# A change to a kernel

A Trainium2 kernel in raw Bass. Each change is traced through the code before it is run; then its result is given, and at the end why.

## The inputs

From the reference program:

~~~python
D_MODEL = 1024
BATCH = 1
SEQ = 1024
DEPTH = 2
DEC_BATCH = 8
DEC_SEQ = 1
PAST_LEN = 8192
PAGE_SIZE = 128
D_LRU = D_MODEL // 2
LRU_HEADS = 8
LRU_HD = D_LRU // LRU_HEADS
LRU_C = 8.0
CONV_W = 4
RET_HEADS = 4
RET_DK = D_MODEL // 16
RET_DV = 2 * RET_DK
D_RET = RET_HEADS * RET_DV
ROPE_BASE = 10000.0
SSD_HD = 64
D_SSD = D_MODEL // 2
SSD_HEADS = D_SSD // SSD_HD
SSD_GROUPS = 2
SSD_DSTATE = 128
SSD_CONV_DIM = D_SSD + 2 * SSD_GROUPS * SSD_DSTATE
D_MIX = D_LRU + D_RET + D_SSD
IN_SIZES = (D_LRU, D_LRU, RET_HEADS * RET_DK, RET_HEADS * RET_DK, D_RET, D_RET, D_SSD, SSD_CONV_DIM, SSD_HEADS)
D_IN = 2 * D_LRU + 2 * RET_HEADS * RET_DK + 2 * D_RET + D_SSD + SSD_CONV_DIM + SSD_HEADS
CHUNK = 128
D_FF = 128 * ((8 * D_MODEL // 3 + 127) // 128)
FFN_CONV_W = 3
EPS = 1e-6
kernel_name = 'hybrid_lru_retention_ssd_convffn_step'
~~~

The reference program's inputs, by name, type and shape:

~~~text
x_prompt: float32 [1, 1024, 1024]
x_sample: float32 [8, 1, 1024]
state_lru_conv: float32 [2, 8, 3, 512]
state_lru_h: float32 [2, 8, 512]
state_ret: float32 [2, 8, 4, 64, 128]
state_ssd_conv: float32 [2, 8, 3, 1024]
state_ssd: float32 [2, 8, 8, 64, 128]
state_ffn_conv: float32 [2, 8, 2, 2816]
norm_mix_g: float32 [2, 1024]
w_in: float32 [2, 1024, 4104]
lru_conv_w: float32 [2, 4, 512]
lru_conv_b: float32 [2, 512]
lru_wr: float32 [2, 8, 64, 64]
lru_br: float32 [2, 512]
lru_wi: float32 [2, 8, 64, 64]
lru_bi: float32 [2, 512]
lru_lambda: float32 [2, 512]
ret_norm_g: float32 [2, 4, 128]
ssd_conv_w: float32 [2, 4, 1024]
ssd_conv_b: float32 [2, 1024]
ssd_dt_bias: float32 [2, 8]
ssd_a_log: float32 [2, 8]
ssd_d: float32 [2, 8]
ssd_norm_g: float32 [2, 512]
w_out: float32 [2, 1536, 1024]
norm_ffn_g: float32 [2, 1024]
ffn_w_up: float32 [2, 1024, 5632]
ffn_conv_w: float32 [2, 3, 2816]
ffn_conv_b: float32 [2, 2816]
ffn_w_down: float32 [2, 2816, 1024]
norm_final_g: float32 [1024]
~~~

## The kernel

This version passes the check below. Parts that the changes do not touch are left out, as marked.

~~~python
from contextlib import ExitStack
import numpy as np
import concourse.bass as bass
from concourse import mybir
ALU = mybir.AluOpType
ACT = mybir.ActivationFunctionType
F32 = mybir.dt.float32
F32R = mybir.dt.float32r
AX_X = mybir.AxisListType.X
P = 128
D_MODEL, SEQ, DEPTH, DEC = 1024, 1024, 2, 8
PAST_LEN = 8192
T = SEQ + DEC
NG = 3
TG = T // NG
# ... lines 16 to 31 left out
I1, I4, I6, I5, I2, I3, I7 = range(7)
FIRST_ENTRIES, PER_BLOCK, LAST_ENTRIES = 8, 18, 22
# ... lines 34 to 120 left out
ENTRIES = FIRST_ENTRIES + PER_BLOCK * LOOPED + LAST_ENTRIES
PIECES = FIRST_ENTRIES + 22 * LOOPED + 26
# ... lines 123 to 129 left out
        self.nc, self.ctx, self.before = nc, ctx, before
        self.sems, self.count, self.at, self.delta = {}, {}, {}, {}
        self.loops, self.turns = [], {}
    def sem(self, kind):
        if kind not in self.sems:
            self.sems[kind] = self.ctx.enter_context(self.nc.semaphore(kind))
        return self.sems[kind]
# ... lines 137 to 154 left out
    def after(self, kind, key=None):
        return self.sem(kind), self.value(kind, key)
class Line:
    def __init__(self, sg, kind):
        self.sg, self.kind, self.n = sg, kind, 0
# ... lines 160 to 185 left out
def build(nc, io, ctx, before):
    sg = Signals(nc, ctx, before)
# ... lines 188 to 193 left out
    y_hi = sb("y_hi", [P, 2, T], F32R)
    with nc.sbuf_tensor("sb_panel4", [P, 4, H], F32) as panel4:
        pass
    y_lo = sb("y_lo", [P, 2, T], F32R)
    rstd = sb("rstd", [P, T])
    raw = sb("raw", [P, 2, T + 3])
# ... lines 200 to 226 left out
    fpt = sb("fpt", [P, 2, T])
# ... lines 228 to 261 left out
    def g3(ap):
        return ap.rearrange("p (g n) -> p g n", g=NG)
    def cols(c):
        return slice(c * CHUNK, (c + 1) * CHUNK)
    def gc(g):
        return slice(g * TG, (g + 1) * TG)
# ... lines 268 to 275 left out
    def Y(u):
        if u == 4:
            return h_hi[:, KD - 2:KD, :], h_lo[:, KD - 2:KD, :]
        return y_hi[:], y_lo[:]
# ... lines 280 to 282 left out
    ta, tb = tab[:, n0], tab[:, n1]
# ... lines 284 to 287 left out
    def plain_bank(n):
        return ps[:, 4:7, :] if n % 2 == 0 else ps[:, 0:3, :]
# ... lines 290 to 302 left out
        sem, n = sg.sem(f"f_raw{f % 3}"), 16 * (f // 3 + 1)
# ... lines 304 to 306 left out
    STEPS = {"f_hi": (ENTRIES, FIRST_ENTRIES, PER_BLOCK), "f_lo": (ENTRIES, FIRST_ENTRIES, PER_BLOCK),
             "f_done": (PIECES, FIRST_ENTRIES, 22), "f_sum": (8 * FB - 8, 0, 8), "f_ev": (14 * FB - 10, 4, 14),
             "f_copy": (2 * FB - 2, 0, 2), "f_gate": (2 * FB, 2, 2),
             "f_y": (2 * FB, 2, 2), "f_yhi": (2 * FB, 2, 2), "f_split": (2 * FB, 2, 2)}
    def seen(kind, layer, b, n, ahead=0):
        per, first, step = STEPS[kind]
        if b is None:
            return sg.sem(kind), layer * per + n
        n += first + ahead * step
        if isinstance(b, int):
            return sg.sem(kind), layer * per + (b * step + n)
        return sg.sem(kind), layer * per + b * step + n
# ... lines 319 to 332 left out
    def h_cols(t, k, g):
        at = (I1 if k < 4 else I2) * 4 * H + (k % 4) * H
        if g == 0:
            return flat(t)[:, at:at + TG]
        if g == 2:
            return flat(t)[:, at + 4 * H + 2 * TG - H:at + 5 * H]
        step = 4 * H - TG
        return flat(t)[:, at + TG:at + TG + 2 * step].rearrange("p (a n) -> p a n", a=2)[:, :, 0:TG // 2]
# ... lines 341 to 343 left out
    y2_hi = p_hi[:, I7].rearrange("p k n -> p (k n)").rearrange("p (j n) -> p j n", j=2)
    y2_lo = p_lo[:, I7].rearrange("p k n -> p (k n)").rearrange("p (j n) -> p j n", j=2)
# ... lines 346 to 350 left out
    fourths = [panel4[:, k, :] for k in range(4)]
    def Yf(last):
        return (y2_hi, y2_lo) if last else (y_hi[:], y_lo[:])
# ... lines 354 to 633 left out
    def _(pool):
        pool.wait_ge(*sg.after("ones_ready"))
        pool.nop().then_inc(sg.sem("w_split_done"), FREE)
# ... lines 637 to 641 left out
        with pool.Fori(0, DEPTH) as layer, sg.loop("layer", DEPTH, layer):
# ... lines 643 to 686 left out
            for e in range(FIRST_ENTRIES):
# ... lines 688 to 703 left out
            pool.wait_ge(*seen("f_done", layer, LOOPED, turn(19)))
            split_half(0, 0, 2)
            pool.wait_ge(*seen("f_done", layer, LOOPED, turn(20)))
            split_half(0, 1, 3).then_inc(sg.sem("w_split_done"), 1)
            pool.wait_ge(*seen("f_done", layer, LOOPED, turn(21)))
            split_half(1, 0, 4).then_inc(sg.sem("w_split_done"), 1)
    @block.tensor
    def _(pe):
        mm = nc.tensor.matmul
        behind = []
        def weights_done():
            if behind:
                q, r = behind.pop()
                pe.wait_ge(*sg.after("p_ready", r))
                pe.nop().then_inc(sg.sem(f"w_used{q}"), 1)
# ... lines 719 to 722 left out
        def three_wide(o, wh, wl, ah, al, first, last):
            for g in range(NG):
                ins = three(o[:, g, 0:TG], wh, wl, ah[:, gc(g)], al[:, gc(g)], first, last)
            return ins
        def bank(r):
            if r >= NB:
                pe.wait_ge(*sg.after(f"p_free{r % NB}", r - NB))
            return ps[:, r % NB, 0:TG]
# ... lines 731 to 763 left out
        def first_out_pieces(u, pieces):
# ... lines 765 to 769 left out
            for k in range(2):
                if k == 0:
                    pe.wait_ge(*sg.after("y_hi", (u, 2)))
                pe.wait_ge(*sg.after("y_hi", (u, k)))
# ... lines 774 to 931 left out
        def gates(u, n):
# ... lines 933 to 943 left out
            for q in range(2):
                h = slice(64 * q, 64 * q + 64)
                ins = mm(ps[:, b0 + q, 0:TG], gate_w[h, j, :], pt[h, XC[u] + j, gc(g)], start=True, stop=True)
# ... lines 947 to 951 left out
        with pe.Fori(0, DEPTH) as layer, sg.loop("layer", DEPTH, layer):
# ... lines 953 to 1039 left out
            def product(b, bank0, e, panel):
# ... lines 1041 to 1043 left out
                for kk in range(4):
                    w = slice(kk * P, (kk + 1) * P)
                    for g in range(2):
                        n = slice(HG * g, HG * g + HG)
                        ins = three(ps[:, bank0 + g, 0:HG], wh[:, w], wl[:, w], p_hi[:, panel, kk, n],
                                    p_lo[:, panel, kk, n], kk == 0, kk == 3)
                ins.then_inc(sg.sem("f_done"), 1)
            def plain_tile(j):
                o = plain_bank(j)
                if j >= 2:
                    pe.wait_ge(*seen("f_ev", layer, None, j - 1))
                for k in range(KD):
# ... lines 1056 to 1058 left out
                    if j == 0:
                        pe.wait_ge(*sg.after("pn_lo", ("h", k)))
                    w = slice(k % 4 * P, k % 4 * P + P)
                    for g in range(NG):
                        og = o[:, g, 0:TG].rearrange("p (a n) -> p a n", a=2) if g == 1 else o[:, g, 0:TG]
# ... lines 1064 to 1066 left out
                    if k % 4 == 3:
                        ins.then_inc(sg.sem("f_done"), 1)
                    if j == 1 and k == 3:
                        spread_rstd("ffn")
            def up_pair(b, pair):
                e, n = 7 * pair, 7 * pair
                pe.wait_ge(*seen("f_ev", layer, b, 5 if pair else -1))
                product(b, P1_BANK[pair], e, I1)
                if pair:
                    pe.wait_ge(*seen("f_ev", layer, b, 4))
                else:
                    pe.wait_ge(*d_freed(layer, b, -1))
                    pe.wait_ge(*sg.after("pn_lo", (I7, 3)))
                product(b, P5_BANK[pair], e + 1, I5)
                if pair:
                    pe.wait_ge(*seen("f_ev", layer, b, 6))
                else:
                    pe.wait_ge(*seen("f_ev", layer, b, 0))
                    pe.wait_ge(*d_freed(layer, b, 0))
                product(b, P2_BANK, e + 2, I2)
                if pair:
                    pe.wait_ge(*seen("f_ev", layer, b, 7))
                product(b, P6_BANK, e + 3, I6)
                pe.wait_ge(*seen("f_copy", layer, b, pair + 1))
                product(b, P1_BANK[pair], e + 4, I7)
                pe.wait_ge(*seen("f_ev", layer, b, n + 1))
                product(b, P2_BANK, e + 5, I3)
                pe.wait_ge(*seen("f_ev", layer, b, n + 2))
                if pair == 0:
                    pe.wait_ge(*sg.after("pn_lo", (I4, 3)))
                product(b, P6_BANK, e + 6, I4)
            def down_piece(b, p, e, at, ys):
                if p < 2:
                    pe.wait_ge(*seen("f_ev", layer, b, 13 + p))
# ... lines 1101 to 1108 left out
                ins.then_inc(sg.sem("f_done"), 1)
# ... lines 1110 to 1116 left out
            with pe.Fori(0, LOOPED) as b, sg.loop("ffn", LOOPED, b):
                up_pair(b, 0)
                up_pair(b, 1)
                pe.wait_ge(*seen("f_split", layer, b, 0))
# ... lines 1121 to 1126 left out
            pe.wait_ge(*seen("f_split", layer, LOOPED, 0))
            for p in range(KD):
                if p == 4:
                    pe.wait_ge(*seen("f_split", layer, LOOPED, 2))
# ... lines 1131 to 1154 left out
    def _(act):
        af = nc.scalar.activation
# ... lines 1157 to 1163 left out
        def part(m, g, key):
            af(h_hi[:, m, :], x[:, m, :], ACT.Identity, scale=gain(m, g)).then_inc(*sg.on("h_hi", (key, m)))
        def refresh(m, g, key):
            square(m, key)
            if m == KD - 2:
                act.wait_ge(sg.sem("f_done"), layer * PIECES + PIECES)
# ... lines 1170 to 1193 left out
        def tap_s(u, j):
# ... lines 1195 to 1199 left out
            af(tile, raw[:, j % 2, 3:T + 3], ACT.Identity, bias=A("ssd_b", t),
               scale=A("ssd_w", 4 * t + 3)).then_inc(*sg.on("tap", (u, j)))
        def tap_l(u, j):
            t = 2 * u + j
            act.wait_ge(*sg.after(f"raw_loaded{j}", (u, j)))
            af(pt[:, XC[u] + j, :], raw[:, j, 3:T + 3], ACT.Identity, bias=A("lru_b", t),
# ... lines 1206 to 1240 left out
        def copy_vg(u, c):
# ... lines 1242 to 1244 left out
            af(vg(c), ps[:, 7, :], ACT.Identity).then_inc(*sg.on("vg_ready", (u, c)))
        def widen_values(u):
            act.wait_ge(*sg.after("rope_done", u))
            act.wait_ge(*values_ready(u))
            for h in range(2):
                wide = raw[:, 1, 0:1024].rearrange("p (b h n) -> p b h n", b=DEC, h=2)[:, :, h, :]
                ins = af(wide, xt(u)[:, h, d].unsqueeze(2).to_broadcast([P, DEC, 64]), ACT.Identity)
# ... lines 1252 to 1260 left out
        def tail(u):
# ... lines 1262 to 1282 left out
            for j in range(2):
                ins = af(yh[:, j, d], ps[:, r % NB, 8 * j:8 * j + 8], ACT.Identity, scale=g[:, j:j + 1])
            ins.then_inc(*sg.on("y_hi", (u, 2)))
            for j in range(2):
                act.wait_ge(*sg.after("turned", (u, j)))
                af(yh[:, j, 0:SEQ].rearrange("p (a n) -> p a n", a=2), ps[:, 4 + 2 * j:6 + 2 * j, :], ACT.Identity,
                   scale=g[:, j:j + 1]).then_inc(*sg.on("y_hi", (u, j)))
                if u == 4 and j == 0:
                    next_mask()
        def next_mask():
            for h in range(2):
                q = slice(64 * h, 64 * h + 64)
                ins = af(qm[q, 128 * h:128 * h + 128], C("qdec", 128, 128)[q], ACT.Identity)
# ... lines 1296 to 1300 left out
        af(w_hi[:, 0, :], w_raw[:, 0, :], ACT.Identity).then_inc(*sg.on("first_hi", 0))
        act.wait_ge(*sg.after("gains_loaded"))
        for m in range(KD):
            if m == 5:
                act.wait_ge(sg.sem("w_raw1"), 16)
                af(w_hi[:, 1, :], w_raw[:, 1, :], ACT.Identity).then_inc(*sg.on("first_hi", 1))
# ... lines 1307 to 1310 left out
        with act.Fori(0, DEPTH) as layer, sg.loop("layer", DEPTH, layer):
# ... lines 1312 to 1316 left out
            af(gf[:], gains[:, bass.ds((layer * 2 + 1) * KD, KD)], ACT.Identity).then_inc(*sg.on("gf_ready"))
# ... lines 1318 to 1320 left out
            af(g3(ev[:, 0, :]), ps[:, 4:7, 0:TG], ACT.Identity).then_inc(*sg.on("t0_free"))
            act.wait_ge(*sg.after("t1_ready"))
            af(g3(ev[:, 1, :]), ps[:, 0:3, 0:TG], ACT.Identity).then_inc(*sg.on("t1_free"))
            root("mix")
            act.wait_ge(*sg.after("dt_done"))
            for g, (_, n) in enumerate(DT):
                q = slice(32 * g, 32 * g + 8)
                ins = af(dtT[q, 0:n], ps[q, 3, 0:n], ACT.Identity)
            ins.then_inc(*sg.on("dt_taken"))
            act.wait_ge(*sg.after("tok_spread", "mix"))
            af(rstd[:, 512:1024], ps[:, 3, :], ACT.Identity).then_inc(*sg.on("rstd_half"))
# ... lines 1332 to 1337 left out
            for u in range(2):
                if u == 1:
# ... lines 1340 to 1346 left out
                    af(tok[0:64, 3:5, 0:64], ps[0:64, 6, 0:128].rearrange("p (a n) -> p a n", a=2),
                       ACT.Identity).then_inc(*sg.on("cumT_ready"))
                    act.wait_ge(*sg.after("small_stored", (0, 1)))
                    act.wait_ge(*sg.after("y_split", 0))
                for j in range(2):
                    t = 2 * u + j
                    for g in range(NG):
# ... lines 1354 to 1356 left out
                        for q in range(2):
                            h, o = slice(64 * q, 64 * q + 64), slice(64 * (1 - q), 64 * (1 - q) + 64)
                            af(pt[h, RG[u] + j, gc(g)], ps[h, b0 + q, 0:TG], ACT.Sigmoid, bias=A("br", t)[h])
                            ins = af(pt[h, 4 + j, gc(g)], ps[o, b0 + q, 0:TG], ACT.Sigmoid, bias=A("bi", t)[o])
# ... lines 1361 to 1381 left out
                for j in range(2):
                    act.wait_ge(*sg.after("y_done", (u, j)))
                    af(y_hi[:, j, :], pt[:, 4 + j, :], ACT.Identity).then_inc(*sg.on("y_hi", (u, j)))
# ... lines 1385 to 1433 left out
            def hi_row(m):
                af(h_row(p_hi, m), x[:, m, :].rearrange("p (a n) -> p a n", a=2), ACT.Identity,
                   scale=gf[:, m:m + 1]).then_inc(*sg.on("pn_hi", ("h", m)))
            def hi_t(panel, kk, t):
                act.wait_ge(*sg.after("pn_t", (panel, kk)))
                if panel == I4:
                    act.wait_ge(*seen("f_done", layer, None, 7))
                af(p_hi[:, panel, kk, :], t, ACT.Identity).then_inc(*sg.on("pn_hi", (panel, kk)))
# ... lines 1442 to 1445 left out
            def hi(b, e, ahead=0):
                if b is not None or e > 2:
                    act.wait_ge(*seen("f_done", layer, b, turn(e - 3) if e > 2 else e - 2, ahead))
                elif e != 1:
                    act.wait_ge(sg.sem(f"w_used{e // 2}"), layer * PAIRS + PAIRS)
                pair, r = e // 7, e % 7
                n = 4 * pair
                if b is None:
                    if e % 2 == 0:
                        act.wait_ge(*f_loaded(layer, None, e // 2))
                    src = f_place(e // 2)[:, 512 * (e % 2):512 * (e % 2) + 512]
                elif e >= 14:
                    fd = 4 + (e - 14) // 2
                    if e % 2 == 0:
                        act.wait_ge(*f_loaded(layer, b, fd))
                    src = f_place(f_slot(b, fd))[:, 512 * (e % 2):512 * (e % 2) + 512]
                elif r == 1:
                    act.wait_ge(*seen("f_sum", layer, b, n + 1, ahead))
                    src = wsum[:]
                else:
                    fa, fb = pair_slots(pair)
                    ra, rb = f_place(f_slot(b, fa)), f_place(f_slot(b, fb))
                    if r == 0:
                        sem, v = f_loaded(layer, b, fa)
                        act.wait_ge(sem, v + 32 * ahead if ahead else v)
                    elif r in (3, 4, 5):
                        act.wait_ge(*seen("f_sum", layer, b, n + {3: 3, 4: 2, 5: 4}[r], ahead))
                    src = (rb if r in (4, 6) else ra)[:, 0:512] if r in (0, 3, 4) else (rb if r == 6 else ra)[:, 512:1024]
                af(w_place(w_hi, e if b is None else e + 2), src, ACT.Identity).then_inc(sg.sem("f_hi"), 1)
            def x_done(m):
                r = RING["out", 5, m, NG - 1] if m < 4 else RING["fin", m, NG - 1]
                act.wait_ge(*sg.after(f"p_free{r % NB}", r))
            act.wait_ge(*sg.after("gf_ready"))
            act.wait_ge(*sg.after("small_stored", (5, 1)))
            for m in range(KD):
                x_done(m)
                square_f(m)
                hi_row(m)
                if m == 5:
                    hi(None, 0)
                    hi(None, 1)
            hi(None, 2)
            def scale_t1(kk):
                act.wait_ge(*sg.after("pn_t", (I5, kk)))
                af(ta, ta, ACT.Identity, scale=gf[:, kk:kk + 1]).then_inc(*sg.on("pn_s", kk))
                act.wait_ge(*sg.after("pn_s", kk))
                hi_t(I5, kk, ta)
            def panels(kk):
                scale_t1(kk)
                hi_t(I6, kk, tb)
                hi_t(I7, kk, ta)
            def A_dyn(blk, j):
                base = COL["ffn_w"]
                out = []
                for k in range(3):
                    out.append(pick(par, base, blk, 6, 3 * j + k))
                out.append(pick(par, COL["ffn_b"], blk, 2, j))
                return out
            def copy_p1(b, pair, ahead=0):
                act.wait_ge(*seen("f_done", layer, b, 7 * pair + 1, ahead))
                act.wait_ge(*seen("f_ev", layer, b, 7 * pair - 1, ahead))
                if pair == 0:
                    act.wait_ge(*sg.after("pn_lo", (I7, 3)))
                af(g2(ta), pair_bank(P1_BANK[pair]), ACT.Identity).then_inc(sg.sem("f_copy"), 1)
            def tap(b, blk, tag, j):
                act.wait_ge(*seen("f_gate", layer, b, j + 1))
                wt = A_dyn(blk, j)
                af(fpt[:, j, :], raw[:, j, 2:T + 2], ACT.Identity, bias=wt[3],
                   scale=wt[2]).then_inc(*sg.on("ffn_tap", (tag, j)))
            def gelu(tag, j):
                act.wait_ge(*sg.after("ffn_conv", (tag, j)))
                af(fpt[:, j, :], fpt[:, j, :], ACT.Gelu_apprx_tanh).then_inc(*sg.on("ffn_gelu", (tag, j)))
            def y_part(b, yh, n, j):
                act.wait_ge(*seen("f_y", layer, b, n + j + 1))
                af(yh[:, j, :], raw[:, j, 2:T + 2], ACT.Identity).then_inc(sg.sem("f_yhi"), 1)
            def ys(b, yh, n):
                for j in range(2):
                    y_part(b, yh, n, j)
            def up_block(b, blk, tag):
                hi(b, 5)
                hi(b, 6)
                hi(b, 7)
                hi(b, 8)
                tap(b, blk, tag, 0)
                hi(b, 9)
                tap(b, blk, tag, 1)
                copy_p1(b, 1)
                hi(b, 10)
                hi(b, 11)
                gelu(tag, 0)
                hi(b, 12)
                hi(b, 13)
                gelu(tag, 1)
            def next_block(b):
                for e in range(3):
                    hi(b, e, 1)
                act.wait_ge(*seen("f_done", layer, b, 0, 1))
                ys(b, y_hi, 0)
                copy_p1(b, 0, 1)
                hi(b, 3, 1)
                hi(b, 4, 1)
            panels(0)
            hi(None, 3)
            root("ffn")
            panels(1)
            hi(None, 4)
            tap(None, 0, "first", 0)
            hi(None, 5)
            panels(2)
            hi(None, 6)
# ... lines 1556 to 1571 stand in the diff
            with act.Fori(0, LOOPED) as b, sg.loop("ffn", LOOPED, b):
                up_block(b, b + 1, "loop")
                for e in range(14, PER_BLOCK):
                    hi(b, e)
                next_block(b)
            up_block(LOOPED, FB - 1, "end")
            for e in (14, 15, 16):
                hi(LOOPED, e)
            ys(LOOPED, y2_hi, 0)
            hi(LOOPED, 17)
            hi(LOOPED, 18)
            def next_tile(m):
                act.wait_ge(*d_freed(layer, LOOPED, 5 + m))
                refresh(m, layer * 2 + 2, "next")
            next_tile(0)
            hi(LOOPED, 19)
            next_tile(1)
            next_tile(2)
            hi(LOOPED, 20)
            next_tile(3)
            hi(LOOPED, 21)
            for m in range(4, KD):
                next_tile(m)
        root("last")
    @block.vector
    def _(dve):
        v = nc.vector
        line = Line(sg, "dve_line")
        stt = v.scalar_tensor_tensor
        def add_square(m, key):
            dve.wait_ge(*sg.after("sq_tile", (key, m)))
            if m == 0:
                v.tensor_copy(rstd[:], ev[:, 0, :]).then_inc(*sg.on("sq_used", (key, 0)))
            else:
                dve.wait_ge(*sg.after("sq_used", (key, m - 1)))
                v.tensor_tensor(rstd[:], rstd[:], ev[:, m % 2, :], ALU.add).then_inc(*sg.on("sq_used", (key, m)))
        def refresh(m, g, key):
            add_square(m, key)
            part(m, g, key)
        def part(m, g, key):
            dve.wait_ge(*sg.after("h_hi", (key, m)))
            gp = gains[:, bass.ds(g * KD + m, 1)] if not isinstance(g, int) else gains[:, g * KD + m:g * KD + m + 1]
            stt(h_lo[:, m, :], x[:, m, :], gp, h_hi[:, m, :].bitcast(F32),
                ALU.mult, ALU.subtract).then_inc(sg.sem("h_split"), 1)
        def token_norm(key, sums):
            dve.wait_ge(*sg.after("tok_sum", key))
            v.tensor_scalar(rt[:, 0:NCH], sums[:, 0:NCH], 1.0 / D_MODEL, EPS, ALU.mult, ALU.add)
            v.tensor_scalar(rt[0:DEC, NCH:NCH + 1], sums[0:DEC, NCH:NCH + 1], 1.0 / D_MODEL, EPS, ALU.mult,
                            ALU.add).then_inc(*sg.on("tok_ms", key))
            dve.wait_ge(*sg.after("tok_root", key))
            v.reciprocal(rt[:], rt[:]).then_inc(*sg.on("tok_rstd", key))
        def take_rstd():
            dve.wait_ge(*sg.after("tok_spread", "mix"))
            v.tensor_copy(rstd[:, 0:512], ps[:, 7, :])
            dve.wait_ge(*sg.after("rstd_half"))
            v.tensor_copy(rstd[:, SEQ:T], ps[:, 4, 400:408]).then_inc(*sg.on("rstd_ready", "mix"))
            dve.wait_ge(*sg.after("rstd_ready", "mix"))
        def evict(p):
            r = RING[p]
            o = ps[:, r % NB, 0:TG]
            dve.wait_ge(*sg.after("p_ready", r))
            if p[0] == "in":
                _, i, g = p
                if i in DIRECT:
                    u, j = DIRECT[i]
                    if g == 0 and j == 0:
                        dve.wait_ge(*sg.after("turned", (u - 2, 1)))
                    into = xt(u)[:, j, gc(g)]
                else:
                    if g == 0:
                        dve.wait_ge(*sg.after(f"ev_stored{EV[i]}", SPILLED[SPILLED.index(i) - 2]))
                    into = ev[:, EV[i], gc(g)]
                v.tensor_tensor(into, o, rstd[:, gc(g)], ALU.mult).then_inc(*sg.on(f"p_free{r % NB}", r))
            else:
                mo, g = p[-2:]
                v.tensor_tensor(x[:, mo, gc(g)], o, x[:, mo, gc(g)], ALU.add).then_inc(*sg.on(f"p_free{r % NB}", r))
        def run(pieces):
            for p in pieces:
                evict(p)
        def conv(dst, src, w, prev, between=((), ())):
# ... lines 1652 to 1839 left out
        def tail(u):
# ... lines 1841 to 1873 left out
            dve.wait_ge(*sg.after("y_hi", (u, 2)))
# ... lines 1875 to 1882 left out
            for j in range(2):
                dve.wait_ge(*sg.after("y_hi", (u, j)))
                hi = yh[:, j, 0:SEQ].rearrange("p (a n) -> p a n", a=2)
                ins = stt(yl[:, j, 0:SEQ].rearrange("p (a n) -> p a n", a=2), ps[:, 4 + 2 * j:6 + 2 * j, :], g[:, j:j + 1],
                          hi.bitcast(F32), ALU.mult, ALU.subtract)
# ... lines 1888 to 1901 left out
        v.nop().then_inc(sg.sem("d_free"), M0)
        v.nop().then_inc(sg.sem("par_free"), FREE)
# ... lines 1904 to 1919 left out
        with dve.Fori(0, DEPTH) as layer, sg.loop("layer", DEPTH, layer):
# ... lines 1921 to 1923 left out
            v.nop().then_inc(*sg.on("sq_used", "mix"))
# ... lines 1925 to 1996 left out
            for u in range(2):
# ... lines 1998 to 2047 left out
                for j in range(2):
                    dve.wait_ge(*sg.after("y_hi", (u, j)))
                    ins = v.tensor_tensor(y_lo[:, j, :], pt[:, 4 + j, :], y_hi[:, j, :].bitcast(F32), ALU.subtract)
# ... lines 2051 to 2117 left out
            def lo_row(m):
                dve.wait_ge(*sg.after("pn_hi", ("h", m)))
                stt(h_row(p_lo, m), x[:, m, :].rearrange("p (a n) -> p a n", a=2), gp(m), h_row(p_hi, m).bitcast(F32),
                    ALU.mult, ALU.subtract).then_inc(*sg.on("pn_lo", ("h", m)))
            def lo_t(panel, kk, t):
                dve.wait_ge(*sg.after("pn_hi", (panel, kk)))
                v.tensor_tensor(p_lo[:, panel, kk, :], t, p_hi[:, panel, kk, :].bitcast(F32),
                                ALU.subtract).then_inc(*sg.on("pn_lo", (panel, kk)))
            def panels(kk):
                dve.wait_ge(*(sg.after("pn_lo", (I7, kk - 1)) if kk else sg.after("sqf_used", KD - 1)))
                v.tensor_tensor(ta, x[:, kk, n1], x[:, kk, n0], ALU.subtract).then_inc(*sg.on("pn_t", (I5, kk)))
                dve.wait_ge(*sg.after("pn_s", kk))
                stt(tb, x[:, 4 + kk, n1], gp(4 + kk), ta, ALU.mult, ALU.subtract).then_inc(*sg.on("pn_t", (I6, kk)))
                dve.wait_ge(*sg.after("pn_t", (I6, kk)))
                stt(fourths[kk], x[:, 4 + kk, n0], gp(4 + kk), tb, ALU.mult, ALU.subtract).then_inc(*sg.on("pn_t", (I4, kk)))
                lo_t(I5, kk, ta)
                dve.wait_ge(*sg.after("pn_lo", (I5, kk)))
                stt(ta, x[:, kk, n0], gp(kk), tb, ALU.mult, ALU.subtract).then_inc(*sg.on("pn_t", (I7, kk)))
                lo_t(I6, kk, tb)
                lo_t(I7, kk, ta)
# ... lines 2138 to 2143 left out
                    dve.wait_ge(*sg.after("small_stored", (5, 1)))
                if mo > 0:
                    square_add(mo - 1)
                    lo_row(mo - 1)
            for mo in range(4, KD):
                for g in range(NG):
                    evict(("fin", mo, g))
                square_add(mo - 1)
                lo_row(mo - 1)
            square_add(KD - 1)
            lo_row(KD - 1)
            dve.wait_ge(*sg.after("small_stored", (5, 1)))
            for j in range(2):
                v.memset(raw[:, j, 0:2], 0.0).then_inc(*line.step())
                dve.wait_ge(*line.last())
            panels(0)
            token_norm("ffn", ps[:, 7, 0:NCH + 1])
            panels(1)
            def evicted(b, n):
                dve.wait_ge(*seen("f_ev", layer, b, n))
            def piece_done(b, n, ahead=0):
                dve.wait_ge(*seen("f_done", layer, b, n, ahead))
            def c11(b, pair, ahead=0):
                piece_done(b, 7 * pair + 3, ahead)
                dve.wait_ge(*seen("f_copy", layer, b, pair + 1, ahead))
                v.tensor_tensor(g2(raw[:, 0, 2:H + 2]), pair_bank(P2_BANK), g2(ta), ALU.add).then_inc(sg.sem("f_ev"), 1)
            def add_p6(b, pair):
                piece_done(b, 7 * pair + 4)
                evicted(b, 7 * pair + 1)
                v.tensor_tensor(g2(tb), pair_bank(P6_BANK), g2(ta), ALU.add).then_inc(sg.sem("f_ev"), 1)
                evicted(b, 7 * pair + 2)
                v.tensor_tensor(g2(ta), pair_bank(P5_BANK[pair]), g2(tb), ALU.add).then_inc(sg.sem("f_ev"), 1)
            def c22(b, pair):
                piece_done(b, 7 * pair + 5)
                evicted(b, 7 * pair + 3)
                v.tensor_tensor(g2(tb), pair_bank(P1_BANK[pair]), g2(tb), ALU.add).then_inc(sg.sem("f_ev"), 1)
                if pair:
                    dve.wait_ge(*stored_to(1, layer, b))
                else:
                    dve.wait_ge(*seen("f_split", layer, b, 0))
                evicted(b, 7 * pair + 4)
                v.tensor_tensor(g2(raw[:, 1, H + 2:T + 2]), pair_bank(P5_BANK[pair]), g2(tb),
                                ALU.add).then_inc(sg.sem("f_ev"), 1)
            def c12(b, pair):
                piece_done(b, 7 * pair + 6)
                if pair:
                    dve.wait_ge(*stored_to(0, layer, b))
                v.tensor_tensor(g2(raw[:, 0, H + 2:T + 2]), pair_bank(P2_BANK), g2(ta), ALU.add).then_inc(sg.sem("f_ev"), 1)
                evicted(b, 7 * pair + 6)
            def c21(b, pair):
                piece_done(b, 7 * pair + 7)
                v.tensor_tensor(g2(raw[:, 1, 2:H + 2]), pair_bank(P6_BANK), g2(tb), ALU.add).then_inc(sg.sem("f_ev"), 1)
                evicted(b, 7 * pair + 7)
            def scaled(j, by):
                return v.tensor_tensor(raw[:, j, 2:T + 2], raw[:, j, 2:T + 2], by, ALU.mult)
            def conv_gate(blk, tag, j):
                dve.wait_ge(*sg.after("ffn_tap", (tag, j)))
                for k in range(2):
                    w = pick(par, COL["ffn_w"], blk, 6, 3 * j + k)
                    pv = pick(par, COL["ffn_prev"], blk, 32, 16 * j + 8 * k, 8)
                    stt(fpt[:, j, 0:SEQ], raw[:, j, k:k + SEQ], w, fpt[:, j, 0:SEQ], ALU.mult,
                        ALU.add).then_inc(*line.step())
                    dve.wait_ge(*line.last())
                    ins = stt(fpt[:, j, SEQ:T], pv, w, fpt[:, j, SEQ:T], ALU.mult, ALU.add)
                    if k == 0:
                        ins.then_inc(*line.step())
                        dve.wait_ge(*line.last())
                ins.then_inc(*sg.on("ffn_conv", (tag, j)))
            def scale_gelu(tag, j):
                dve.wait_ge(*sg.after("ffn_gelu", (tag, j)))
                v.tensor_tensor(fpt[:, j, :], fpt[:, j, :], rstd[:], ALU.mult).then_inc(*line.step())
            def y_rest(b, n, yh, yl, j):
                dve.wait_ge(*seen("f_yhi", layer, b, n + j + 1))
                return v.tensor_tensor(yl[:, j, :], raw[:, j, 2:T + 2], yh[:, j, :].bitcast(F32), ALU.subtract)
            def plain_done(j):
                piece_done(None, 2 * j + 2)
            def plain_gate(j):
                plain_done(j)
                v.tensor_tensor(g3(raw[:, j, 2:T + 2]), plain_bank(j)[:, :, 0:TG], g3(rstd[:]),
                                ALU.mult).then_inc(sg.sem("f_ev"), 1)
# ... lines 2224 to 2235 stand in the diff
                c12(b, 0)
                scaled(0, rstd[:]).then_inc(sg.sem("f_gate"), 1)
                c21(b, 0)
                scaled(1, rstd[:]).then_inc(sg.sem("f_gate"), 1)
                conv_gate(blk, tag, 0)
                c11(b, 1)
                conv_gate(blk, tag, 1)
                add_p6(b, 1)
                c22(b, 1)
                c12(b, 1)
                scale_gelu(tag, 0)
                c21(b, 1)
                dve.wait_ge(*line.last())
            def times_gelu(j):
                scaled(j, fpt[:, j, :]).then_inc(sg.sem("f_y"), 1)
            def down(b, p, mo):
                piece_done(b, 15 + p)
                v.tensor_tensor(g3(x[:, mo, :]), down_bank(p)[:, :, 0:TG], g3(x[:, mo, :]),
                                ALU.add).then_inc(sg.sem("d_free"), 1)
            dve.wait_ge(*sg.after("tok_spread", "ffn"))
            v.tensor_copy(rstd[:, 0:512], ps[:, 7, :])
            v.tensor_copy(rstd[:, 512:1024], ps[:, 3, :])
            v.tensor_copy(rstd[:, SEQ:T], ps[:, 4, 400:408]).then_inc(*sg.on("rstd_ready", "ffn"))
            dve.wait_ge(*sg.after("rstd_ready", "ffn"))
            plain_gate(0)
            panels(2)
            conv_gate(0, "first", 0)
            plain_gate(1)
            scale_gelu("first", 0)
# ... lines 2265 to 2281 stand in the diff
                times_gelu(0)
                down(b, 0, 0)
                scale_gelu("loop", 1)
                down(b, 1, 1)
                dve.wait_ge(*line.last())
                times_gelu(1)
                for p in range(2, KD):
                    down(b, p, p)
                y_rest(b, 0, y_hi, y_lo, 0).then_inc(sg.sem("f_split"), 1)
                y_rest(b, 0, y_hi, y_lo, 1).then_inc(sg.sem("f_split"), 1)
                dve.wait_ge(*seen("f_split", layer, b, -1, 1))
                c11(b, 0, 1)
            up_block(LOOPED, FB - 1, "end")
            times_gelu(0)
            down(LOOPED, 0, 0)
            scale_gelu("end", 1)
            down(LOOPED, 1, 1)
            dve.wait_ge(*line.last())
            times_gelu(1)
            y_rest(LOOPED, 0, y2_hi, y2_lo, 0).then_inc(sg.sem("f_split"), 1)
            y_rest(LOOPED, 0, y2_hi, y2_lo, 1).then_inc(sg.sem("f_split"), 1)
            for p in range(2, 4):
                down(LOOPED, p, p)
            dve.wait_ge(*seen("f_split", layer, LOOPED, 2))
            v.nop().then_inc(*sg.on("par_free"))
            for mo in range(KD):
                if mo < 4:
                    dve.wait_ge(*d_freed(layer, LOOPED, mo + 1))
                if mo == KD - 1:
                    add_square(mo - 1, "next")
                down(LOOPED, 4 + mo, mo)
                if mo == KD - 1:
                    part(mo - 1, layer * 2 + 2, "next")
                elif mo >= 1:
                    refresh(mo - 1, layer * 2 + 2, "next")
            part(KD - 1, layer * 2 + 2, "next")
        dve.wait_ge(*sg.after("tok_sum", "most"))
        v.tensor_scalar(rt[:, 0:NCH], ps[:, 7, 0:NCH], 1.0 / D_MODEL, EPS, ALU.mult, ALU.add)
        v.tensor_scalar(rt[0:DEC, NCH:NCH + 1], ps[0:DEC, 7, NCH:NCH + 1], 1.0 / D_MODEL, EPS, ALU.mult,
                        ALU.add).then_inc(*line.step())
        dve.wait_ge(*line.last())
        dve.wait_ge(*sg.after("tok_sum", "last"))
        stt(rt[:, 0:NCH], ps[:, 3, 0:NCH], 1.0 / D_MODEL, rt[:, 0:NCH], ALU.mult, ALU.add)
        stt(rt[0:DEC, NCH:NCH + 1], ps[0:DEC, 3, NCH:NCH + 1], 1.0 / D_MODEL, rt[0:DEC, NCH:NCH + 1], ALU.mult,
            ALU.add).then_inc(*sg.on("tok_ms", "last"))
        dve.wait_ge(*sg.after("tok_root", "last"))
        v.reciprocal(rt[:], rt[:]).then_inc(*sg.on("tok_rstd", "last"))
        wide = ps[:, 0:3, :].rearrange("p a n -> p (a n)")
        for m in range(KD):
            gp = gains[:, 2 * DEPTH * KD + m:2 * DEPTH * KD + m + 1]
            for n, s in enumerate(parts(m)):
                if m == 0:
                    dve.wait_ge(*sg.after("spread", n))
                stt(out_tile(m)[:, s], x[:, m, s], gp, wide[:, s], ALU.mult, ALU.mult).then_inc(*sg.on("y_ready", (m, n)))
    return sg
def constants():
    f8 = np.float64
    log_g = np.log1p(-np.exp2(-5.0 - np.arange(RET_H, dtype=f8)))
    i = np.arange(CHUNK, dtype=f8)
    con = np.zeros((P, NCON), np.float32)
    def put(name, a):
        a = np.asarray(a, np.float32)
        con[:a.shape[0], CON[name]:CON[name] + a.shape[1]] = a
    causal = (i[:, None] <= i[None, :])
    put("causal", causal)
    for h in range(RET_H):
        con[:, CON["decay"] + h * 128:CON["decay"] + (h + 1) * 128] = \
            np.where(causal, np.exp(-(i[:, None] + 1.0) * log_g[h]), 0)
        con[:, CON["kdec"] + h] = np.exp((CHUNK - 1.0 - i) * log_g[h])
        rows = slice(64 * (h % 2), 64 * (h % 2) + 64)
        c = CON["qdec"] + 128 * (h // 2)
        con[rows, c:c + 128] = np.exp((i + 1.0) * log_g[h])[None, :]
        con[rows, CON["cdec"] + h // 2] = np.exp(CHUNK * log_g[h])
        con[rows, CON["gamma"] + h // 2] = np.exp(log_g[h])
    half = RET_DK // 2
    freqs = np.float32(10000.0) ** (-np.arange(half, dtype=np.float32) / np.float32(half))
    pos = np.concatenate([np.arange(SEQ), np.full(DEC, PAST_LEN)]).astype(np.float32)
    ang = (freqs[:, None] * pos[None, :]).astype(np.float32).astype(f8)
    cos = np.tile(np.cos(ang), (4, 1)).astype(np.float32)
    sin = np.tile(np.concatenate([-np.sin(ang), np.sin(ang)]), (2, 1)).astype(np.float32)
# ... lines 2362 to 2518 left out
    before = program(bacc.Bacc("TRN2", target_bir_lowering=False, num_devices=1, dynamic_dma_scratch_size=1024), arrays, None)
# ... lines 2520 to 2523 left out
~~~

## The check

Each version is built for the chip and then run in the instruction-level simulator with its race detector on. The run must end, and the outputs must be finite and agree with the reference within bounds. A version can fail by a data race, a semaphore race, a deadlock, NaN or inf, wrong values, a read of memory that it has not written, or a refusal by the build. The simulator fills memory that was never written with NaN and refuses most reads of bytes that still belong to an earlier tile.

## Change 1, to the kernel above

~~~diff
--- before.py
+++ after.py
@@ -1556,16 +1556,23 @@
             hi(None, 7)
             gelu("first", 0)
             tap(None, 0, "first", 1)
-            hi(0, 0)
-            panels(3)
             act.wait_ge(*seen("f_done", layer, None, 1))
             y_part(0, y_hi, -2, 0)
+            scale_t1(3)
+            hi_t(I6, 3, tb)
+            hi(0, 0)
+            for kk in range(2):
+                hi_t(I4, kk, fourths[kk])
+            hi_t(I7, 3, ta)
             hi(0, 1)
-            for kk in range(4):
+            for kk in range(2, 4):
                 hi_t(I4, kk, fourths[kk])
+            hi(0, 2)
+            act.wait_ge(*seen("f_done", layer, None, FIRST_ENTRIES))
+            act.wait_ge(*seen("f_split", layer, 0, -1))
+            af(g3(raw[:, 0, 2:T + 2]), plain_bank(3)[:, :, 0:TG], ACT.Identity).then_inc(sg.sem("f_ev"), 1)
+            copy_p1(0, 0)
             gelu("first", 1)
-            hi(0, 2)
-            copy_p1(0, 0)
             hi(0, 3)
             hi(0, 4)
             y_part(0, y_hi, -2, 1)
@@ -2224,12 +2231,17 @@
                 evicted(None, j + 1)
                 v.nop().then_inc(sg.sem("f_gate"), 1)
             def plain_up(j):
-                plain_done(2 + j)
                 dve.wait_ge(*stored_to(j, layer, None))
-                v.tensor_tensor(g3(raw[:, j, 2:T + 2]), plain_bank(2 + j)[:, :, 0:TG], g3(fpt[:, j, :]),
-                                ALU.mult).then_inc(sg.sem("f_ev"), 1)
-                evicted(None, j + 3)
-                v.nop().then_inc(sg.sem("f_y"), 1)
+                if j == 0:
+                    plain_done(2)
+                    v.tensor_tensor(g3(raw[:, 0, 2:T + 2]), plain_bank(2)[:, :, 0:TG], g3(fpt[:, 0, :]),
+                                    ALU.mult).then_inc(sg.sem("f_ev"), 1)
+                    evicted(None, 3)
+                    v.nop().then_inc(sg.sem("f_y"), 1)
+                else:
+                    evicted(None, 4)
+                    v.tensor_tensor(raw[:, 1, 2:T + 2], raw[:, 0, 2:T + 2], fpt[:, 1, :],
+                                    ALU.mult).then_inc(sg.sem("f_y"), 1)
             def up_block(b, blk, tag):
                 add_p6(b, 0)
                 c22(b, 0)
@@ -2265,17 +2277,19 @@
             dve.wait_ge(*line.last())
             plain_up(0)
             panels(3)
+            for kk in range(2):
+                lo_t(I4, kk, fourths[kk])
+            dve.wait_ge(*sg.after("pn_lo", (I4, 1)))
+            y_rest(0, -2, y_hi, y_lo, 0).then_inc(sg.sem("f_split"), 1)
             conv_gate(0, "first", 1)
-            lo_t(I4, 0, fourths[0])
             scale_gelu("first", 1)
             dve.wait_ge(*line.last())
             plain_up(1)
-            for kk in range(1, 4):
+            dve.wait_ge(*seen("f_y", layer, 0, 0))
+            c11(0, 0)
+            for kk in range(2, 4):
                 lo_t(I4, kk, fourths[kk])
             dve.wait_ge(*sg.after("pn_lo", (I4, 3)))
-            y_rest(0, -2, y_hi, y_lo, 0).then_inc(sg.sem("f_split"), 1)
-            dve.wait_ge(*seen("f_split", layer, 0, -1))
-            c11(0, 0)
             y_rest(0, -2, y_hi, y_lo, 1).then_inc(sg.sem("f_split"), 1)
             with dve.Fori(0, LOOPED) as b, sg.loop("ffn", LOOPED, b):
                 up_block(b, b + 1, "loop")
~~~

### Trace

1. The hunks, in diff order.
   - ACT: `y_part(0, y_hi, -2, 0)` moves ahead of panel 3. `panels(3)` is opened into `scale_t1(3)`, `hi_t(I6, 3, tb)` and `hi_t(I7, 3, ta)`, with `hi(0, 0)` and two I4 splits between. `hi(0, 2)` moves too. A new ACT copy takes PSUM banks 0-2 into `raw[:, 0]` and increments `f_ev`. `copy_p1(0, 0)` goes ahead of `gelu("first", 1)`.
   - DVE `plain_up`: for j=1 it now waits `f_ev` and multiplies `raw[:, 0]` by `fpt[:, 1]` into `raw[:, 1]`, incrementing `f_y` directly.
   - DVE sequence: I4 lo 0 and 1 and `y_rest` 0 move before `conv_gate(0, "first", 1)`. `c11(0, 0)` moves before I4 lo 2 and 3, behind a wait on `f_y`. The `f_split` wait in front of `c11` goes.

2. Semaphore values in layer 0. `seen("f_split", layer, 0, -1)` is 2-1 = 1. `seen("f_y", layer, 0, 0)` is 2. `seen("f_ev", layer, 0, n)` is 4+n. `seen("f_done", layer, 0, n)` is 8+n. `f_ev` comes from `plain_gate` (1, 2), `plain_up(0)` (3), the ACT copy (4) and `c11` (5), so the count per layer is unchanged. Layer 1 adds `layer * per` to each.

3. Can the two engines' `f_ev` increments swap? DVE reaches 3, waits `evicted(None, 3)`, and only then increments `f_y` to 1. ACT's `y_part` waits `f_y` ≥ 1, so increment 4 follows 3. `c11`'s increment follows `evicted(None, 4)` on DVE. The sequence is total and no wait has two possible sources.

4. Does the copy overwrite `raw[:, 0]` too soon? Its earlier content is the j=0 product. Readers are ACT `y_part` 0 and DVE `y_rest` 0. `y_rest` waits `f_yhi` 1, set when `y_part` completes, then sets `f_split` to 1; ACT waits for that 1. The gate store from `raw[:, 0]` was waited by `stored_to(0, layer, None)` in `plain_up(0)`. `conv_gate(0, "first", 1)` may run at the same time but indexes `raw[:, 1, ...]` only. Every reader is ordered.

5. Source and operands of the copy. `plain_bank(3)` is `ps[:, 0:3, :]`; columns 0:TG with TG = 344 give 3*344 = 1032 = T, and `g3` of `raw[:, 0, 2:T + 2]` has the same shape. ACT waits `f_done` ≥ 8, the last piece of tile 3. ScalarE may read PSUM, as the Trainium skill's PSUM page states; the destination is fp32 SBUF.

6. Can PE write banks 0-2, or collide, during the copy? In `up_pair(0, 0)` product e waits `f_ev` 3 and product e+1 adds `pn_lo (I7, 3)`, while e+2 waits `f_ev` 4. The P1 and P5 bank numbers are left out. Those PE waits are unchanged: at `f_ev` 3 tile 3's bank was not yet evicted in the old code either, and `f_ev` 4 still means it is.

7. `plain_up(1)`: does it read the right data? After `f_ev` 4, `raw[:, 0]` holds up tile 1, and `fpt[:, 1]` was finished by `scale_gelu("first", 1)` with `line.last()` waited. The product into `raw[:, 1]` is the old one. Writing `raw[:, 1]` is ordered after `conv_gate` through `ffn_conv`, ACT's gelu and `ffn_gelu`, after ACT's tap through `ffn_tap`, and after the store by `stored_to(1, ...)`. The removed `plain_done(3)` is implied by `f_ev` 4.

8. `c11(0, 0)` then overwrites the first half of `raw[:, 0]`. `plain_up(1)` read it on the same engine, and `f_y` ≥ 2 waits for that instruction's completion. `y_rest` 0 finished before the copy, hence before `f_ev` 4, which covers the removed `f_split` wait. `ta` comes through `f_copy` 1, bank P2 through `f_done` 11.

9. `y_lo` reuses the freed `panel4` space. `panel4` takes 4*516 = 2064 words, `y_lo` 2*1032 = 2064, so `y_lo[:, 0]` covers `fourths[0]` and `[1]`, and `y_lo[:, 1]` covers 2 and 3. Does the early `y_rest` 0 destroy unread panels? DVE waits `pn_lo (I4, 1)`; each `lo_t` waited for its `pn_hi`, so ACT and DVE have both read 0 and 1. Fourths 2 and 3 are untouched until `y_rest` 1, behind `pn_lo (I4, 3)`. That boundary is exact.

10. Does early I4 splitting overwrite normalised rows? With T=1032 and H=516, `h_cols` for k<4 covers panels 0 and 1 (I1, I4). `hi_t` for I4 waits `f_done` 7, which is tile 3 after k=3, the last reader of those rows. The lo half follows through `pn_hi`. Tile 3's k≥4 reads lie in panels 4 and 5.

11. Cycle on panel 3? DVE `panels(3)` follows `plain_up(0)`, and ACT's `y_part` needs that same `f_y` 1. `scale_t1(3)` and `hi_t(I6, 3, tb)` meet DVE's order. `hi(0, 0)` waits `f_done` 6, and I4 splits 0, 1 wait 7: tile 3 needs `f_ev` 2 and entries already converted by `hi(None, 7)`. Then `hi_t(I7, 3, ta)` releases DVE's `lo_t(I7, 3, ta)`. Increment order on `pn_hi` becomes I5, I6, I4 0, I4 1, I7; none of the inserted ones needs DVE past that point.

12. Cycle around the copy? `hi(0, 1)` waits `f_done` 7 and `f_sum` 1; `hi(0, 2)` waits `f_done` 8. The copy needs `f_split` 1, issued before `conv_gate` for j=1. `copy_p1(0, 0)` needs `f_done` 9, `f_ev` 3 and `pn_lo (I7, 3)`; product 0 needs only `f_ev` 3 and its weights. Then ACT does `gelu("first", 1)`, freeing DVE's `scale_gelu`. No wait points back.

13. Does early `c11` stall? It needs `f_done` 11: products 0-2 use `hi(0, 0..2)`, `pn_lo (I7, 3)` and `f_ev` 4. Of the products, only product 6 asks for I4's `pn_lo (I4, 3)`, while ACT's splits 2 and 3 stand before the copy. ACT's `hi(0, 3)`, `hi(0, 4)` and second `y_part` (`f_y` 2) do not need `c11`. `y_rest` 1 waits `f_yhi` 2 and brings `f_split` to 2, which `c22` and PE expect. The Pool lines are left out; the order of `hi` entries they follow is unchanged.

14. Rewriting `ta` in `copy_p1` follows `lo_t(I7, 3, ta)` through `pn_lo (I7, 3)`, which follows ACT's own read; `tb` is rewritten in `add_p6` after `pn_lo (I4, 3)`. These hazards end there.

15. Weighing: no fault was found. The riskiest new access is the ACT copy into `raw[:, 0]`, closed by `act.wait_ge(*seen("f_split", layer, 0, -1))`; next is `y_rest` 0 over `panel4`, closed by the wait on `pn_lo (I4, 1)`. The remaining doubt is in the left-out bank and Pool lines. The forecast is a pass.

Verdict before the run: it passes the check (chance of passing: 87 in 100).

### Result

The version passed the check. It also gave the right result on a Trainium2 chip.

## Why change 1 passed

A near version failed with a data race:

~~~text
RaceCondition: Single-core race (core 0)
WRITE(sb_y_lo) without proper synchronization with prior op READ(sb_panel4) which is Activation instruction #383, but this WRITE is only synchronized with Activation instructions through #381.
Prior Instruction I-9722 : ACT Activation wait:S[f_done]>=R[Activation_tmp_9711] out=[dt.float32r@sb_p_hi_set+2064:[[14448, 128], [1, 516]]] in=[dt.float32@sb_panel4_set:[[2064, 128], [1, 516]], 0, 1, 0] func=ActivationFunctionType.Identity  update:S[pn_hi]++1
[cut]
~~~

From that version to this one:

~~~diff
--- before.py
+++ after.py
@@ -1562,7 +1562,9 @@
             hi_t(I6, 3, tb)
             hi(0, 0)
+            for kk in range(2):
+                hi_t(I4, kk, fourths[kk])
             hi_t(I7, 3, ta)
             hi(0, 1)
-            for kk in range(4):
+            for kk in range(2, 4):
                 hi_t(I4, kk, fourths[kk])
             hi(0, 2)
@@ -2276,4 +2278,7 @@
             plain_up(0)
             panels(3)
+            for kk in range(2):
+                lo_t(I4, kk, fourths[kk])
+            dve.wait_ge(*sg.after("pn_lo", (I4, 1)))
             y_rest(0, -2, y_hi, y_lo, 0).then_inc(sg.sem("f_split"), 1)
             conv_gate(0, "first", 1)
@@ -2283,5 +2288,5 @@
             dve.wait_ge(*seen("f_y", layer, 0, 0))
             c11(0, 0)
-            for kk in range(4):
+            for kk in range(2, 4):
                 lo_t(I4, kk, fourths[kk])
             dve.wait_ge(*sg.after("pn_lo", (I4, 3)))
~~~

The tightest place is memory shared by two names. `panel4` is taken and released inside a `with`, and `y_lo` is the next buffer. Each is 2064 words per partition (4*516 and 2*1032), so `y_lo[:, 0]` covers `fourths[0]` and `fourths[1]`. The change moves `y_rest` for j=0 ahead of `conv_gate(0, "first", 1)`. What keeps it right is the pair of `lo_t(I4, kk, fourths[kk])` before it, closed by `dve.wait_ge(*sg.after("pn_lo", (I4, 1)))`. Each `lo_t` first waits for ACT's `pn_hi`, so both engines have read those two quarters. Quarters 2 and 3 stay until `y_rest` for j=1, behind `(I4, 3)`.

The near version ran all four I4 splits later and issued `y_rest` for j=0 right after `panels(3)`. The message names the read of `sb_panel4` at offset 0 by ACT #383, writing `sb_p_hi` at 2064 = I4*4*516, which is the split of `fourths[0]`. The `y_lo` write was ordered with ACT only through #381. The DVE `lo_t` reads also came after that write. In the kernel before the change, the `(I4, 3)` wait preceded `y_rest`. The rule comes from the message: a write must be ordered after every earlier read of the same bytes, whatever the tensor's name.

The trace in hindsight. The forecast was right. Step 9 decided it: it added up 2064 words for both buffers, set the boundary between `fourths[1]` and `fourths[2]`, and named the `pn_lo (I4, 1)` wait that the near version lacks. Step 10 supports it: ACT's early I4 splits are safe after `f_done` 7, since k below 4 fills panels 0 and 1 only. Step 6 rested on left-out bank numbers, step 4 on the left-out body of `stored_to`, step 13 on left-out Pool lines. The simulator pass settles the bank and cycle doubts for the simulator; the run on the chip gave the right result.

To carry over. When a write is moved earlier in a kernel where one buffer is released and the next takes its space, map the write's words onto the old buffer and check that a wait covers each engine's last read of exactly those words.
